# A change to a kernel

A Trainium2 kernel in raw Bass. Each change is traced through the code before it is run; then its result is given, and at the end why.

## The inputs

From the reference program:

~~~python
D_MODEL = 1024
BATCH = 1
SEQ = 512
DEPTH = 2
CTX_LEN = 256
GRID_W = 64
Q_BLOCK = 128
ROPE_THETA = 10000.0
EPS = 1e-6
HEAD_DIM = 64
N_BRANCH = 4
BRANCH_WIDTH = 4 * HEAD_DIM
MLA_HEADS = 4
MLA_Q_LORA = 192
MLA_KV_LORA = 128
MLA_NOPE = 64
MLA_ROPE = 32
MLA_V = 64
MLA_QK = MLA_NOPE + MLA_ROPE
NA_HEADS = 4
NA_ROWS = 8
NA_COLS = 16
DIFF_HEADS = 4
DIFF_DIM = 32
GQA_HEADS = 4
GQA_KV_HEADS = 2
D_FF = 4 * D_MODEL
SPLIT_SIZES = (MLA_Q_LORA, MLA_KV_LORA, MLA_ROPE,
               3 * NA_HEADS * HEAD_DIM,
               3 * DIFF_HEADS * 2 * DIFF_DIM,
               (GQA_HEADS + 2 * GQA_KV_HEADS) * HEAD_DIM,
               N_BRANCH * D_MODEL)
IN_COLS = sum(SPLIT_SIZES)
kernel_name = 'hybrid_gated_branch_dit_block'
_drawn_inputs = setup_inputs
def setup_inputs(seed: int = 0) -> dict:
    key = jax.random.key(seed)
    k = jax.random.split(key, 31)
    L, D = DEPTH, D_MODEL
    def nrm(i, shape, scale):
        return scale * jax.random.normal(k[i], shape, jnp.float32)
    def gain(i, shape):
        return 1.0 + nrm(i, shape, 0.1)
    return {
        'x': nrm(0, (BATCH, SEQ, D), 1.0),
        'c': nrm(1, (BATCH, D), 1.0),
        'ctx': nrm(2, (BATCH, CTX_LEN, D), 1.0),
        'c_ctx': nrm(3, (D,), 1.0),
        'w_ada': nrm(4, (L, D, 6 * D), 0.5 * D ** -0.5),
        'b_ada': nrm(5, (L, 6 * D), 0.02),
        'g_norm1': gain(6, (L, D)),
        'g_norm2': gain(7, (L, D)),
        'w_in': nrm(8, (L, D, IN_COLS), D ** -0.5),
        'g_mla_qa': gain(9, (L, MLA_Q_LORA)),
        'w_mla_uq': nrm(10, (L, MLA_Q_LORA, MLA_HEADS * MLA_QK), MLA_Q_LORA ** -0.5),
        'g_mla_kva': gain(11, (L, MLA_KV_LORA)),
        'w_mla_ukv': nrm(12, (L, MLA_KV_LORA, MLA_HEADS * (MLA_NOPE + MLA_V)), MLA_KV_LORA ** -0.5),
        'g_mla_q': gain(13, (L, MLA_QK)),
        'g_mla_k': gain(14, (L, MLA_QK)),
        'g_na_q': gain(15, (L, HEAD_DIM)),
        'g_na_k': gain(16, (L, HEAD_DIM)),
        'na_rpb': nrm(17, (L, NA_HEADS, 2 * NA_ROWS - 1, 2 * NA_COLS - 1), 0.02),
        'g_diff_q': gain(18, (L, DIFF_DIM)),
        'g_diff_k': gain(19, (L, DIFF_DIM)),
        'diff_lq1': nrm(20, (L, DIFF_DIM), 0.1),
        'diff_lk1': nrm(21, (L, DIFF_DIM), 0.1),
        'diff_lq2': nrm(22, (L, DIFF_DIM), 0.1),
        'diff_lk2': nrm(23, (L, DIFF_DIM), 0.1),
        'g_diff_sub': gain(24, (L, 2 * DIFF_DIM)),
        'g_gqa_q': gain(25, (L, HEAD_DIM)),
        'g_gqa_k': gain(26, (L, HEAD_DIM)),
        'w_branch': nrm(27, (L, N_BRANCH, BRANCH_WIDTH, D), BRANCH_WIDTH ** -0.5),
        'w_out': nrm(28, (L, D, D), D ** -0.5),
        'w_up': nrm(29, (L, D, D_FF), D ** -0.5),
        'w_down': nrm(30, (L, D_FF, D), D_FF ** -0.5),
    }
def setup_inputs(seed=0):
    import zlib
    import numpy as np
    out = dict(_drawn_inputs(seed))
    spreads = {}
    factors = {'g_norm1': 3.587,
     'g_mla_qa': 8.0,
     'g_mla_kva': 8.0,
     'g_mla_q': 8.0,
     'g_mla_k': 8.0,
     'g_na_q': 8.0,
     'g_na_k': 8.0,
     'na_rpb': 8.0,
     'g_diff_q': 8.0,
     'g_diff_k': 8.0,
     'diff_lq1': 8.0,
     'diff_lk1': 8.0,
     'diff_lq2': 8.0,
     'diff_lk2': 8.0,
     'g_diff_sub': 3.187,
     'g_gqa_q': 8.0,
     'g_gqa_k': 8.0}
    for name, (base, spread) in spreads.items():
        noise = np.random.default_rng([zlib.crc32(name.encode()), seed]).standard_normal(out[name].shape)
        drawn = base * np.exp(spread * noise) if base else spread * noise
        out[name] = __import__('jax').numpy.asarray(drawn.astype(out[name].dtype))
    for name, factor in factors.items():
        out[name] = (out[name] * factor).astype(out[name].dtype)
    return out
~~~

## The kernel

This version passes the check below. Parts that the changes do not touch are left out, as marked.

~~~python
import math
from contextlib import ExitStack
import numpy as np
import concourse.bass as bass
from concourse import mybir
D, DEPTH, S, C = 1024, 2, 512, 256
T = S + C
P = 128
KT = D // P
GW, GR = 64, S // 64
HD, NH = 64, 4
QL, KVL, RD, NOPE, QK = 192, 128, 32, 64, 96
# ... lines 13 to 20 left out
CQ, NAQ, DQ, GQ, CKV, KR, NAK, NAV, DK, DV, GK, GV = np.cumsum(
    [0, 192, 256, 256, 256, 128, 32, 256, 256, 256, 256, 128]).tolist()
MLO = NAK
NZ, NP4, NO, NM = 20, 32, 8, 64
# ... lines 25 to 41 left out
def program(nc, a, out):
# ... lines 43 to 45 left out
    with ctx:
        sem = lambda name: ctx.enter_context(nc.semaphore(name))
        persistent = lambda name, shape, dt=f32: ctx.enter_context(nc.sbuf_tensor(name, shape, dt))
        x_sb = persistent("x_sb", [P, KT, T])
# ... lines 50 to 54 left out
        rstd = persistent("rstd", [P, T])
        ident = persistent("ident", [P, P])
        ones = persistent("ones", [P, P])
        eps_sb = persistent("eps_sb", [P, 1])
# ... lines 59 to 61 left out
        b_sb = persistent("b_sb", [P, DEPTH, ADAN])
        gn_sb = persistent("gn_sb", [P, DEPTH, 2, KT])
        mod = persistent("mod", [P, DEPTH, ADAN, 2])
        nscale = persistent("nscale", [P, DEPTH, 2, KT, 2])
# ... lines 66 to 73 left out
        KB = 1024
        Z_END = NT * ZC * 4
        F1 = Z_END
        Y0 = F1 + 2 * KT * T * 4
        A0 = (nc.sbuf_usable_end - (Y0 + 25 * KB)) // 64 * 64
        assert nc.sbuf_base <= A0
        at = lambda name, off, shape, dt=f32: nc.alloc_sbuf_tensor_at(name, shape, dt, offset=A0 + off)
        z = at("z", 0, [P, NT, ZC])
# ... lines 82 to 88 stand in the diff
        n_b = at("n_b", Y0 + 6 * KB, [P, 2, T])
        r_sb = at("r_sb", Y0, [P, 2, T])
        q_sb = at("q_sb", Y0 + 6 * KB, [P, 2, T])
        tmp_z = [at("tmp_z0", Y0, [P, NT, 256]), at("tmp_z1", Y0 + 6 * KB, [P, NT, 256])]
        ss_z = at("ss_z", Y0 + 12 * KB, [P, 256])
        ukv_sb = at("ukv_sb", Y0 + 13 * KB, [P, 512])
        uq_sb = at("uq_sb", Y0 + 15 * KB, [P, 2, 384])
        rope_sb = at("rope_sb", Y0 + 18 * KB, [P, NTL, 192])
        small = at("small", Y0 + 21 * KB, [P, SM])
        A_ = F1
        cT = at("cT", A_ + 9 * KB, [P, 3, T])
        mlaq = at("mlaq", A_ + 24 * KB, [P, NT, 384])
        mlak = at("mlak", A_ + 33 * KB, [P, NT, 384])
        mlav = at("mlav", A_ + 42 * KB, [P, NT, 256])
        QT = at("QT", A_, [P, 2, T])
        KTr = at("KTr", A_ + 6 * KB, [P, 4, T])
        QTm = at("QTm", A_, [P, 4, T])
        KTm = at("KTm", A_ + 12 * KB, [P, 4, T])
        na_T = at("na_T", A_ + 18 * KB, [P, NH, 384])
        na_tab = ada_w[:, 0, :]
        na_mask = at("na_mask", Y0 + 13 * KB, [P, 896])
        Pp = [at("Pp0", Y0, [P, T]), at("Pp1", Y0 + 3 * KB, [P, T])]
        Pq = [at("Pq0", A_ + 18 * KB, [P, T]), at("Pq1", A_ + 21 * KB, [P, T])]
        PTs = at("PTs", Y0 + 6 * KB, [P, 2, T])
        ps = ctx.enter_context(nc.psum_tensor("ps", [P, 8, 512], f32))
        flat = ps[:, :, :].rearrange("p b c -> p (b c)")
        ada_ps = ps[:, 7, :]
        const_in = sem("const_in")
        late_in = sem("late_in")
        na_in = sem("na_in")
        w_in = [sem("w_in0"), sem("w_in1")]
        w_rounded = sem("w_rounded")
        w_ready = sem("w_ready")
        w_used = sem("w_used")
        x_in = sem("x_in")
        ada_first = [sem(f"ada_first{j}") for j in range(4)]
        ada_step = sem("ada_step")
        ada_summed = sem("ada_summed")
        ada_in = [sem("ada_in0"), sem("ada_in1")]
# ... lines 128 to 134 stand in the diff
        piece_t = sem("piece_t")
        piece_c, piece_a = sem("piece_c"), sem("piece_a")
        up_done, up_copied = sem("up_done"), sem("up_copied")
        s_ready, max_ready, exp_done = sem("s_ready"), sem("max_ready"), sem("exp_done")
        diff_done = sem("diff_done")
        pt_ready, pt_copied = sem("pt_ready"), sem("pt_copied")
        o_ready, o_done = sem("o_ready"), sem("o_done")
        ot_ready, ot_hi, ot_lo = sem("ot_ready"), sem("ot_hi"), sem("ot_lo")
        bank_free = sem("bank_free")
        sig_ready = sem("sig_ready")
        y_hi, y_ready = sem("y_hi"), sem("y_ready")
        a_hi, a_ready = sem("a_hi"), sem("a_ready")
        c_sig, c_ready, lam_e = sem("c_sig"), sem("c_ready"), sem("lam_e")
        lat_sums, lat_roots, lat_inv, lat_prepared = sem("lat_sums"), sem("lat_roots"), sem("lat_inv"), sem("lat_prepared")
        sub_sums, sub_roots, sub_inv, sub_prepared = sem("sub_sums"), sem("sub_roots"), sem("sub_inv"), sem("sub_prepared")
        rows_prepared = sem("rows_prepared")
        relu_ready, gated = sem("relu_ready"), sem("gated")
        lam_s, pool_step = sem("lam_s"), sem("pool_step")
        out_done = sem("out_done")
        block = ctx.enter_context(nc.Block())
        segs = lambda l: [(0, S), (S, C)] if l == 0 else [(0, S)]
        both = [(0, S), (S, C)]
# ... lines 157 to 180 left out
        units = {l: {b: [(h, t) for h in HEADS[b] for t in TILE_ORDER[l]] for b in BR} for l in range(DEPTH)}
        nmaps = {b: 2 if is_diff(b) else 1 for b in BR}
        diff_base = lambda l, b: sum(len(units[k]["diff0"]) * 2 for k in range(l)) + (len(units[l]["diff0"]) if b == "diff1" else 0)
        def unit_base(l, b):
            u = m = 0
            for k in range(DEPTH):
# ... lines 187 to 203 left out
        def up_pieces(l):
            return [(z, col, w, n, [(cT[0:w, i, :], None)]) for i, (col, w, n) in
                    enumerate(((CQ, P, ntq(l)), (CQ + P, 64, ntq(l)), (CKV, P, NT)))]
# ... lines 207 to 237 left out
        NSTEP = NP4 + NO + NM
        up_list = lambda l: [("q", t) for t in range(ntq(l))] + [("kv", t) for t in range(NT)]
        up_base = lambda l: sum(len(up_list(k)) for k in range(l))
        h_base = lambda l: l * 3 * KT
        std_seen = lambda l: 2 + 4 * l
        ADA_STEPS = (1, 3, 5, 9, 11, 13)
        LAST_PHASE = 1 + 4 * DEPTH
# ... lines 245 to 251 stand in the diff
            phase[me] += 1
            for other in PH:
                if other != me:
                    eng.wait_ge(PH[other], phase[me])
# ... lines 256 to 262 left out
        def rope(e, link, src, c0, heads, stride, d, tab, tmp):
# ... lines 264 to 271 left out
            cos = rope_sb[:, :, tab:tab + d].unsqueeze(2).to_broadcast([P, NTL, heads, d])
            link(e.tensor_tensor(v, v, cos, ALU.mult))
            link(e.tensor_tensor(v, v, w, ALU.add))
        @block.sync
# ... lines 276 to 286 stand in the diff
                sp.dma_start(w_raw[:, k, 0:width], src).then_inc(w_in[k], 16)
            for l in range(DEPTH):
                c0 = CH0(l)
# ... lines 290 to 292 left out
                with sp.Fori(0, KT) as m:
                    for b in range(4):
                        load(m * 4 + (c0 + b), a["wp"][l * NP4 + 4 * m + b], WMAX, b % 2)
                c0 += NP4
                for j in range(NO):
                    load(c0 + j, a["wo"][l * NO + j], KT * P, j % 2)
                c0 += NO
                with sp.Fori(0, 4) as q:
                    for j in range(16):
                        load(q * 16 + (c0 + j), a["wm"][l * NM + 16 * q + j], KT * P, j % 2)
            sp.wait_ge(dve_phase, LAST_PHASE)
            sp.dma_start(out, x_sb[:, :, 0:S]).then_inc(out_done, 16)
            sp.wait_ge(out_done, 16)
        @block.gpsimd
        def _(pool):
            chain = [0]
            def link(ins):
                chain[0] += 1
                ins.then_inc(pool_step, 1)
                pool.wait_ge(pool_step, chain[0])
            def sums(src, c0, heads, d, nt, tmp, ss):
# ... lines 314 to 318 left out
                while n % 2 == 0:
                    n = n // 2
                    link(nc.gpsimd.tensor_tensor(w[:, :, :, 0:n], w[:, :, :, 0:n], w[:, :, :, n:2 * n], ALU.add))
                for i in range(1, n):
                    link(nc.gpsimd.tensor_tensor(w[:, :, :, 0:1], w[:, :, :, 0:1], w[:, :, :, i:i + 1], ALU.add))
                link(nc.gpsimd.tensor_scalar(ss, w[:, :, :, 0], 1.0 / d, EPS, ALU.mult, ALU.add))
# ... lines 325 to 328 left out
            for l in range(DEPTH):
# ... lines 330 to 336 left out
                square = z[:, :, CQ:CQ + QL]
                sums(z, GK, 2, HD, NT, square, ss_m[:, 48:60])
                for src, o, nt in ((mlaq, 0, nq), (mlak, 24, NT)):
                    ss = ss_m[:, o:o + 4 * nt].rearrange("p (t h) -> p t h", h=NH)
                    for j in range(2):
                        sums(src, 2 * QK * j, 2, QK, nt, square, ss[:, :, 2 * j:2 * j + 2])
# ... lines 343 to 359 left out
                with pool.Fori(1, KT) as m:
                    for b in range(4):
                        low(m * 4 + (c0 + b), WMAX, b)
                c0 += NP4
                for j in range(NO):
                    low(c0 + j, KT * P, j % SLOTS)
                c0 += NO
                with pool.Fori(0, 4) as q:
                    for j in range(16):
                        low(q * 16 + (c0 + j), KT * P, j % SLOTS)
        def residual(l, part, m, sg, p):
            for i, (t0, tn) in enumerate(sg):
                ins = nc.vector.scalar_tensor_tensor(
                    x_sb[:, m, t0:t0 + tn], ps[:, 3 * p + 2 * i, 0:tn], mod[:, l, part * KT + m, i:i + 1],
                    x_sb[:, m, t0:t0 + tn], ALU.mult, ALU.add)
            ins.then_inc(bank_free, 1)
        @block.scalar
        def _(act):
            chain = [0]
            def link(ins):
                chain[0] += 1
                ins.then_inc(act_step, 1)
                act.wait_ge(act_step, chain[0])
            def high(c, width, k, first=False):
                act.wait_ge(w_in[k % 2], (c // 2) * 16 + 16 if isinstance(c, int) else c * 8 + (16 - 8 * (k % 2)))
# ... lines 385 to 404 stand in the diff
                        act.wait_ge(h_ready, n * KT + kt - 1)
                    for v, (t0, tn) in enumerate(sg):
                        ins = nc.scalar.activation(n_a[:, kt % 2, t0:t0 + tn], n_b[:, kt % 2, t0:t0 + tn], ACT.Identity,
                                                   bias=mod[:, l, (3 * which) * KT + kt, v:v + 1],
                                                   scale=nscale[:, l, which, kt, v:v + 1])
                        if v < len(sg) - 1:
                            continue
                        link(ins)
                    tt = sg[-1][0] + sg[-1][1]
                    nc.scalar.activation(dst[:, 0, kt, 0:tt], n_a[:, kt % 2, 0:tt], ACT.Copy).then_inc(modded, 1)
# ... lines 415 to 430 stand in the diff
                        s0 = ss_off[p[0]]
                        s1 = s0 + (ntq(l) if p[5] else NT) * p[2]
                        ins = nc.scalar.activation(ss_z[:, s0:s1], ss_z[:, s0:s1], ACT.Sqrt)
                    ins.then_inc(rt_ready, 1)
                for g in range(5):
                    n = zt(l, g)
                    for tt in range(n):
                        if tt == 3 and g in (2, 4):
                            roots(g // 2 - 1)
                        if tt == n - 2:
# ... lines 441 to 443 left out
                        k = zbase(l, g) + tt
                        act.wait_ge(z_prod, k + 1)
                        nc.scalar.activation(z[:, tt, g * ZG:(g + 1) * ZG], ps[:, k % 4, 0:ZG],
# ... lines 447 to 449 left out
                def copy_pieces(todo, base):
                    for i, (src, col, w, n, dsts) in enumerate(todo):
# ... lines 452 to 455 left out
                        for dst, keep in dsts:
                            ins = nc.scalar.activation(dst[:, 0:n * P], piece, ACT.Copy,
                                                       scale=1.0 if keep is None else keep)
# ... lines 459 to 464 left out
                for b in BR:
                    ub, mb = unit_base(l, b)
                    us = units[l][b]
                    def exps(u):
# ... lines 469 to 472 left out
                        for mp in range(nmaps[b]):
                            m = u * nmaps[b] + mp
                            act.wait_ge(max_ready, mb + m + 1)
                            dst = (Pq if mp else Pp)[u % 2]
                            s = flat[:, S_BANK[m % 2] * 512:S_BANK[m % 2] * 512 + T]
                            e = (ub + u) % 8
                            W = P * len(kts)
                            if b == "na" and t < NTL:
                                L = W - C
                                nc.scalar.activation(dst[:, 0:L], dst[:, 0:L], ACT.Exp, bias=nmax[:, e, 0, 0:1],
                                                     accum_out=rsum[:, e, 0, 0:1])
                                nc.scalar.activation(dst[:, L:W], s[:, 512:512 + C], ACT.Exp, bias=nmax[:, e, 0, 0:1],
                                                     accum_out=rsum[:, e, 0, 1:2]).then_inc(exp_done, 1)
                            else:
                                nc.scalar.activation(dst[:, 0:W], s[:, 0:W], ACT.Exp, bias=nmax[:, e, mp, 0:1],
# ... lines 488 to 496 left out
                    for u in range(len(us)):
# ... lines 498 to 500 left out
                        if u == ROOT_UNIT and b == "na":
                            act.wait_ge(lat_sums, l + 1)
                            for s0, s1 in ((0, 4 * ntq(l)), (24, 60)):
                                ins = nc.scalar.activation(ss_m[:, s0:s1], ss_m[:, s0:s1], ACT.Sqrt)
                            ins.then_inc(lat_roots, 1)
                        if u == ROOT_UNIT and b == "gqa":
                            act.wait_ge(sub_sums, l + 1)
                            nc.scalar.activation(ss_z[:, 0:4 * ntq(l)], ss_z[:, 0:4 * ntq(l)], ACT.Sqrt).then_inc(sub_roots, 1)
                    if b != BR[-1]:
                        nb = BR[BR.index(b) + 1]
                        copy_pieces(pieces(l, nb), piece_base(l, nb))
                for i in range(8):
                    act.wait_ge(ot_ready, l * 8 + i + 1)
                    tn = ntq(l) * P
# ... lines 515 to 521 stand in the diff
                    for n in range(2):
                        act.dma_start(ada_w[:, n, :], a["w_ada"][ADA0 + n]).then_inc(ada_in[n], 16)
                with act.Fori(0, KT) as m:
                    for bb in range(4):
                        act.wait_ge(w_used, m * 4 + (cb + bb + 1))
                        p = bb % 2
                        for i, (t0, tn) in enumerate(sg):
                            ins = nc.scalar.activation(sig[:, p, t0:t0 + tn],
                                                       ps[:, 3 * p, 0:tn] if i == 0 else ps[:, 3 * p + 2, 0:tn], ACT.Sigmoid)
                        ins.then_inc(sig_ready, 1)
                        high(m * 4 + (cb + bb + 4), WMAX, bb)
                        if ada_on and bb % 2 == 1:
                            act.wait_ge(ada_summed, m * 2 + (2 + bb // 2 + 1))
                            for i in range(2):
                                act.dma_start(ada_w[:, i, :], a["w_ada"][m * 4 + (ADA0 + bb + 1 + i)]).then_inc(ada_in[i], 16)
                barrier(act, "act")
                tt = sg[-1][0] + sg[-1][1]
# ... lines 539 to 548 stand in the diff
                        c = q * 16 + (cb + j)
                        act.wait_ge(w_used, c + 1)
                        if j < 8:
                            p = j % 2
                            for i, (t0, tn) in enumerate(sg):
                                ins = nc.scalar.activation(r_sb[:, p, t0:t0 + tn],
                                                           ps[:, 3 * p + 2 * i, 0:tn], ACT.Relu)
                            ins.then_inc(relu_ready, 1)
                            act.wait_ge(relu_ready, q * 8 + (l * 32 + j + 1))
                            nc.scalar.activation(act0[:, 0, j, 0:tt], r_sb[:, p, 0:tt], ACT.Square).then_inc(a_hi, 1)
                        if not last:
                            high(c + 4, KT * P, j % SLOTS)
                        elif j < 12:
# ... lines 562 to 567 stand in the diff
                            for i in range(2):
                                act.dma_start(ada_w[:, i, :], a["w_ada"][q * 12 + (ADAN + 2 * n + 2 + i)]).then_inc(ada_in[i], 16)
                with act.Fori(0, 3) as q:
                    quarter(q, False)
                quarter(3, True)
                barrier(act, "act")
        @block.vector
        def _(dve):
            chain = [0]
            def link(ins):
                chain[0] += 1
                ins.then_inc(dve_step, 1)
                dve.wait_ge(dve_step, chain[0])
            tt_op = nc.vector.tensor_tensor
            def row_products(w, acc, n, count):
                for kt in range(KT):
                    for v in range(2):
# ... lines 585 to 588 left out
                        else:
                            dve.wait_ge(ada_step, count + (2 * kt + v - 1))
                            ins = nc.vector.scalar_tensor_tensor(o, wk, csilu[:, kt, v:v + 1], o, ALU.mult, ALU.add)
                        ins.then_inc(ada_summed if (kt, v) == (KT - 1, 1) else ada_step, 1)
            def take_mod(l, j0, j1):
                src = ada_ps[:, l * 2 * ADAN + 2 * j0:l * 2 * ADAN + 2 * j1].rearrange("p (j v) -> p j v", v=2)
                link(tt_op(mod[:, l, j0:j1, :], src, b_sb[:, l, j0:j1].unsqueeze(2).to_broadcast([P, j1 - j0, 2]), ALU.add))
            def take_scale(l, which):
                j0 = (3 * which + 1) * KT
# ... lines 598 to 610 stand in the diff
                    tt_op(n_b[:, kt % 2, 0:tt], x_sb[:, kt, 0:tt], rstd[:, 0:tt], ALU.mult).then_inc(normed, 1)
                times(0)
                for kt in range(KT):
                    if kt + 1 < KT:
                        times(kt + 1)
                    dve.wait_ge(modded, n * KT + kt + 1)
                    tt_op(dst[:, 1, kt, 0:tt], n_a[:, kt % 2, 0:tt], dst[:, 0, kt, 0:tt].bitcast(f32),
                          ALU.subtract).then_inc(h_ready, 1)
                norm_no["dve"] += 1
            def sums(src, c0, heads, d, nt, tmp, ss):
                v = src[:, 0:nt, c0:c0 + heads * d]
                w = tmp[:, 0:nt, 0:heads * d]
                link(tt_op(w, v, v, ALU.mult))
                link(nc.vector.tensor_reduce(ss, w.rearrange("p t (h d) -> p t h d", d=d), AX.X, ALU.add))
                return nc.vector.tensor_scalar(ss, ss, 1.0 / d, EPS, ALU.mult, ALU.add)
            def inverse(ss, mul):
                link(nc.vector.reciprocal(ss, ss))
                if mul != 1.0:
                    link(nc.vector.tensor_scalar(ss, ss, mul, None, ALU.mult))
            nc.vector.memset(ones[:], 1.0)
# ... lines 631 to 635 left out
            ins = nc.vector.memset(eps_sb[:], EPS)
            link(ins)
            dve.drain().then_inc(bank_free, 2)
            dve.wait_ge(c_sig, 1)
            dve.wait_ge(const_in, 16 * 4)
            tt_op(csilu[:], c_sb[:], csig[:], ALU.mult).then_inc(c_ready, 1)
            dve.wait_ge(c_ready, 1)
# ... lines 643 to 648 stand in the diff
            barrier(dve, "dve")
# ... lines 650 to 656 stand in the diff
                        src, col, w, n, dsts = todo[i]
                        dve.wait_ge(piece_t, base + i + 1)
                        piece = flat[0:w, S_BANK[0] * 512:S_BANK[0] * 512 + n * P]
                        for dst, keep in dsts:
                            if keep is None:
                                ins = nc.vector.tensor_copy(dst[:, 0:n * P], piece)
                            else:
                                ins = nc.vector.tensor_scalar(dst[:, 0:n * P], piece, keep, None, ALU.mult)
# ... lines 665 to 688 left out
                for i, (u, v) in enumerate((("lq1", "lk1"), ("lq2", "lk2"))):
                    u, v = GO[u][0], GO[v][0]
                    link(tt_op(lam_p[:, i, :], small[:, u:u + DD], small[:, v:v + DD], ALU.mult))
                    ins = nc.vector.tensor_reduce(lam_t[:, i:i + 1], lam_p[:, i, :], AX.X, ALU.add)
                ins.then_inc(lam_s, 1)
                copy_pieces(up_pieces(l), piece_base(l, "up"), 0, 3)
                for i in range(len(up_list(l))):
# ... lines 696 to 698 left out
                    if kind == "q":
                        nc.vector.tensor_copy(mlaq[:, t, :], ps[:, bank, 0:384]).then_inc(up_copied, 1)
                    else:
                        nc.vector.tensor_copy(mlak[:, t, :].rearrange("p (h d) -> p h d", d=QK)[:, :, 0:NOPE],
                                              ps[:, bank, 0:256].rearrange("p (h d) -> p h d", d=NOPE))
                        nc.vector.tensor_copy(mlak[:, t, :].rearrange("p (h d) -> p h d", d=QK)[:, :, NOPE:QK],
                                              z[:, t, KR:KR + RD].unsqueeze(1).to_broadcast([P, NH, RD]))
                        nc.vector.tensor_copy(mlav[:, t, :], ps[:, bank, 256:512]).then_inc(up_copied, 1)
                dve.wait_ge(lam_e, l + 1)
                link(tt_op(neglam[:], lam_t[:, 3:4], lam_t[:, 2:3], ALU.subtract))
                link(nc.vector.tensor_scalar(neglam[:], neglam[:], -lam_init, None, ALU.add))
                copy_pieces(pieces(l, "na"), piece_base(l, "na"), 0, 4)
                dve.wait_ge(na_in, 32 * (l + 1))
                for b in BR:
# ... lines 713 to 741 left out
                    def combine(u):
# ... lines 743 to 745 left out
                        link(nc.vector.reciprocal(rinv[:, e, :], rsum[:, e, :, 0]))
                        link(nc.vector.scalar_tensor_tensor(rinv[:, e, 1:2], rinv[:, e, 1:2], neglam[:, 0:1],
                                                            rsum[:, e, 0, 0:1], ALU.mult, ALU.mult))
                        nc.vector.scalar_tensor_tensor(Pp[u % 2][:, 0:W], Pq[u % 2][:, 0:W], rinv[:, e, 1:2],
                                                       Pp[u % 2][:, 0:W], ALU.mult, ALU.add).then_inc(diff_done, 1)
                    def outputs(u):
                        h, t = us[u]
                        e = (ub + u) % 8
                        if not is_diff(b):
                            dve.wait_ge(exp_done, mb + u + 1)
                            if b == "na" and t < NTL:
                                link(tt_op(rsum[:, e, 0, 0:1], rsum[:, e, 0, 0:1], rsum[:, e, 0, 1:2], ALU.add))
                            link(nc.vector.reciprocal(rinv[:, e, 0:1], rsum[:, e, 0, 0:1]))
                        dve.wait_ge(o_ready, ub + u + 1)
                        nc.vector.tensor_scalar(o_dest(b, h, t), ps[:, O_BANK + u % 2, 0:HD],
# ... lines 761 to 765 left out
                    for u in range(len(us)):
# ... lines 767 to 775 left out
                        if u == ROOT_UNIT + 1 and b == "na":
                            dve.wait_ge(lat_roots, l + 1)
                            link(nc.vector.reciprocal(ss_m[:, 0:4 * ntq(l)], ss_m[:, 0:4 * ntq(l)]))
                            link(nc.vector.tensor_scalar(ss_m[:, 0:4 * ntq(l)], ss_m[:, 0:4 * ntq(l)], QK ** -0.5, None, ALU.mult))
                            nc.vector.reciprocal(ss_m[:, 24:60], ss_m[:, 24:60]).then_inc(lat_inv, 1)
                        if u == ROOT_UNIT + 1 and b == "gqa":
                            dve.wait_ge(sub_roots, l + 1)
                            link(nc.vector.reciprocal(ss_z[:, 0:4 * ntq(l)], ss_z[:, 0:4 * ntq(l)]))
# ... lines 784 to 788 left out
                for i in range(8):
                    dve.wait_ge(ot_hi, l * 8 + i + 1)
                    tn = ntq(l) * P
# ... lines 792 to 798 stand in the diff
                        p = bb % 2
                        dve.wait_ge(sig_ready, m * 4 + (l * NP4 + bb + 1))
                        for i, (t0, tn) in enumerate(sg):
                            src = ps[:, 3 * p + 1, 0:tn] if i == 0 else ps[:, 3 * p + 2, C:2 * C]
                            dst = y_sb[:, m, t0:t0 + tn] if bb == 0 else sig[:, p, t0:t0 + tn]
                            ins = tt_op(dst, sig[:, p, t0:t0 + tn], src, ALU.mult)
                        tt = sg[-1][0] + sg[-1][1]
                        if bb:
                            ins.then_inc(gated, 1)
                            dve.wait_ge(gated, m * 3 + (l * 24 + bb))
                            ins = tt_op(y_sb[:, m, 0:tt], y_sb[:, m, 0:tt], sig[:, p, 0:tt], ALU.add)
                        ins.then_inc(bank_free, 1)
                        dve.wait_ge(bank_free, m * 4 + (fb + bb + 1))
# ... lines 812 to 816 left out
                if l == 0:
                    dve.wait_ge(ada_used, NP4 // 2)
# ... lines 819 to 821 left out
                fb += NP4
                for kt in range(KT):
                    dve.wait_ge(y_hi, l * KT + kt + 1)
                    tt_op(act0[:, 1, kt, 0:tt], y_sb[:, kt, 0:tt], act0[:, 0, kt, 0:tt].bitcast(f32),
                          ALU.subtract).then_inc(y_ready, 1)
# ... lines 827 to 837 stand in the diff
                            tt_op(q_sb[:, j % 2, 0:tt], r_sb[:, j % 2, 0:tt], r_sb[:, j % 2, 0:tt], ALU.mult).then_inc(bank_free, 1)
                            dve.wait_ge(bank_free, q * 16 + (fb + j + 1))
                            tt_op(act0[:, 1, j, 0:tt], q_sb[:, j % 2, 0:tt], act0[:, 0, j, 0:tt].bitcast(f32),
                                  ALU.subtract).then_inc(a_ready, 1)
                        else:
                            dve.wait_ge(w_used, q * 16 + (cb + j + 1))
                            residual(l, 5, j - 8, sg, j % 2)
                            dve.wait_ge(bank_free, q * 16 + (fb + j + 1))
                        if l == 0 and j in ADA_STEPS:
                            n = ADA_STEPS.index(j)
                            for i in range(2):
# ... lines 849 to 856 stand in the diff
                    take_scale(1, 0)
                    take_scale(1, 1)
                barrier(dve, "dve")
# ... lines 860 to 875 stand in the diff
                        before(i)
                    for n, (w, h) in enumerate(((w_hi, 0), (w_hi, 1), (w_lo, 0))):
                        for o, (t0, tn) in zip(outs, sg):
                            ins = mm(o[:, 0:tn], w[:, slot, kt * P:kt * P + P], act_t[:, h, act_kt + i, t0:t0 + tn],
                                     start=i == 0 and n == 0, stop=i == len(kts) - 1 and n == 2)
                return ins
            def column_sums(acc, n, col):
                for i in range(n):
                    for v in range(2):
                        ins = mm(col(2 * i + v), acc[:, v, i * P:(i + 1) * P], ones[:, 0:1], start=True, stop=True)
                return ins
# ... lines 887 to 903 stand in the diff
                        for k in (zbase(l, g) + tt, zbase(l, g) + tt + 1):
                            if g == 0 and tt == 0:
                                pe.wait_ge(std_ready, std_seen(l))
                            if k >= 4:
                                pe.wait_ge(z_copied, k - 3)
                        for kt in range(KT):
                            if tt == 0 and kt % 2 == 0:
                                pe.wait_ge(w_ready, c0 + 4 * g + kt // 2 + 1)
                            if g == 0 and tt == 0:
                                pe.wait_ge(h_ready, h_base(l) + kt + 1)
                            slot, w0 = (4 * g + kt // 2) % SLOTS, (kt % 2) * ZG
                            for ti in (tt, tt + 1):
                                k = zbase(l, g) + ti
                                for i, (h, w) in enumerate(((0, w_hi), (1, w_hi), (0, w_lo))):
                                    ins = mm(ps[:, k % 4, 0:ZG], act1[:, h, kt, ti * P:ti * P + P], w[:, slot, w0:w0 + ZG],
# ... lines 919 to 921 left out
                            if tt == n - 2 and kt % 2 == 1:
# ... lines 923 to 946 left out
                for i, piece in enumerate(up_pieces(l)):
                    transpose_piece(i, piece, bases("up"), 0)
                wait_pieces("up")
                for i, (kind, t) in enumerate(up_list(l)):
# ... lines 951 to 953 left out
                    if kind == "q":
                        mm(ps[:, bank, 0:384], cT[:, 0, t * P:t * P + P], uq_sb[:, 0, :], start=True, stop=False)
                        ins = mm(ps[:, bank, 0:384], cT[0:64, 1, t * P:t * P + P], uq_sb[0:64, 1, :], start=False, stop=True)
# ... lines 957 to 1032 left out
                cb, fb = c0 + NZ, 2 + l * NSTEP
                def h_rows(base):
                    return lambda kt: pe.wait_ge(h_ready, h_base(l) + base * KT + kt + 1)
                with pe.Fori(0, KT) as m:
                    for bb in range(4):
                        p = bb % 2
                        pe.wait_ge(w_ready, m * 4 + (cb + bb + 1))
                        pe.wait_ge(bank_free, m * 4 + (fb + bb - 1))
                        chunk_products([ps[:, 3 * p, :], ps[:, 3 * p + 2, 0:C]], bb, range(8), act0, 0, sg,
                                       h_rows(1) if bb == 0 else None)
                        chunk_products([ps[:, 3 * p + 1, :], ps[:, 3 * p + 2, C:2 * C]], bb, range(8, 10), act1, 2 * bb,
                                       sg).then_inc(w_used, 1)
                        if l == 0 and bb % 2 == 1:
                            pe.wait_ge(ada_summed, m * 2 + (2 + bb // 2 + 1))
                            column_sums(ada_acc, 2, lambda i: ada_ps[:, bass.ds(m * 8 + (2 * ADA0 + 2 * (bb - 1) + i), 1)]
                                        ).then_inc(ada_used, 1)
                barrier(pe, "pe")
                cb, fb = cb + NP4, fb + NP4
                for j in range(NO):
                    p = j % 2
                    pe.wait_ge(w_ready, cb + j + 1)
                    pe.wait_ge(bank_free, fb + j - 1)
                    def y_rows(kt):
                        pe.wait_ge(y_ready, l * KT + kt + 1)
# ... lines 1057 to 1063 stand in the diff
                        p = j % 2
                        pe.wait_ge(w_ready, q * 16 + (cb + j + 1))
                        pe.wait_ge(bank_free, q * 16 + (fb + j - 1))
                        def a_rows(kt):
                            pe.wait_ge(a_ready, q * 8 + (l * 32 + kt + 1))
                        chunk_products([ps[:, 3 * p, :], ps[:, 3 * p + 2, :]], j % SLOTS, range(8),
                                       act1 if j < 8 else act0, 0, sg, a_rows if j == 8 else h_rows(2) if j == 0 else None).then_inc(w_used, 1)
                        if l == 0 and j - 2 in ADA_STEPS:
                            n = ADA_STEPS.index(j - 2)
                            pe.wait_ge(ada_summed, q * 6 + (2 + NP4 // 2 + n + 1))
                            column_sums(ada_acc, 2, lambda i: ada_ps[:, bass.ds(q * 24 + (2 * ADAN + 4 * n + i), 1)]
                                        ).then_inc(ada_used, 1)
                barrier(pe, "pe")
def kernel(x, c, ctx, c_ctx, w_ada, b_ada, g_norm1, g_norm2, w_in, g_mla_qa, w_mla_uq, g_mla_kva, w_mla_ukv,
# ... lines 1078 to 1081 left out
    L = DEPTH
# ... lines 1083 to 1085 left out
    arrays = {"xT": np.ascontiguousarray(feature(tokens).transpose(0, 2, 1)),
# ... lines 1087 to 1107 left out
    arrays["wp"] = np.concatenate([gates, wb], -1).reshape(L * NP4, P, WMAX)
    arrays["wo"] = tiles(np.asarray(w_out), P).reshape(L * NO, P, KT * P)
# ... lines 1110 to 1144 left out
    ins = {"in_" + k: v for k, v in arrays.items()}
# ... lines 1146 to 1149 left out
~~~

## The check

Each version is built for the chip and then run in the instruction-level simulator with its race detector on. The run must end, and the outputs must be finite and agree with the reference within bounds. A version can fail by a data race, a semaphore race, a deadlock, NaN or inf, wrong values, a read of memory that it has not written, or a refusal by the build. The simulator fills memory that was never written with NaN and refuses most reads of bytes that still belong to an earlier tile.

## Change 1, to the kernel above

~~~diff
--- before.py
+++ after.py
@@ -82,7 +82,7 @@
         act0 = at("act0", 0, [P, 2, KT, T], f32r)
         act1 = at("act1", F1, [P, 2, KT, T], f32r)
         ada_init = at("ada_init", 0, [P, ADA0, KT * P])
-        ada_acc0 = at("ada_acc0", Y0, [P, 2, KT * P])
+        ada_acc0 = at("ada_acc0", Y0 + 6 * KB, [P, 2, KT * P])
         sig = at("sig", 48 * KB, [P, 2, T])
         y_sb = at("y_sb", Y0, [P, KT, T])
         n_a = at("n_a", Y0, [P, 2, T])
@@ -128,7 +128,9 @@
         ada_used = sem("ada_used")
         pe_phase, act_phase, dve_phase = sem("pe_phase"), sem("act_phase"), sem("dve_phase")
         act_step, dve_step = sem("act_step"), sem("dve_step")
-        sq_ready, ssq_done = sem("sq_ready"), sem("ssq_done")
+        sq_ready = sem("sq_ready")
+        sq_added = sem("sq_added")
+        ssq_done = sem("ssq_done")
         std_ready, normed, modded, h_ready = sem("std_ready"), sem("normed"), sem("modded"), sem("h_ready")
         z_prod, z_copied = sem("z_prod"), sem("z_copied")
         ss_ready, rt_ready = sem("ss_ready"), sem("rt_ready")
@@ -245,7 +247,8 @@
         n_up = lambda l: up_base(l) + len(up_list(l))
         ROOT_UNIT = 12
         phase = {"pe": 0, "act": 0, "dve": 0}
-        norm_no, norm_f = {"act": 0, "dve": 0}, {"act": 0, "dve": 0, "pe": 0}
+        norm_no = {"act": 0, "dve": 0}
+        stat_base = lambda f: (KT * f, (KT - 1) * f)
         PH = {"pe": pe_phase, "act": act_phase, "dve": dve_phase}
         def barrier(eng, me):
             eng.drain().then_inc(PH[me], 1)
@@ -276,11 +279,12 @@
         def _(sp):
             for dst, src in ((c_sb, a["cT"]), (b_sb, a["b_ada"]), (gn_sb, a["gn"]), (ident, a["ident"])):
                 sp.dma_start(dst[:], src).then_inc(const_in, 16)
-            for j in (0, 2, 1, 3):
+            for j in (2, 0, 3, 1):
+                if j == 1:
+                    sp.dma_start(x_sb[:], a["xT"]).then_inc(x_in, 16)
                 n = ADA0 // 4
                 sp.dma_start(ada_init[:, j * n:(j + 1) * n, :],
                              a["w_ada"][j * n:(j + 1) * n].rearrange("j p n -> p j n")).then_inc(ada_first[j], 16)
-            sp.dma_start(x_sb[:], a["xT"]).then_inc(x_in, 16)
             def load(c, src, width, k):
                 if not isinstance(c, int) or c >= 2:
                     sp.wait_ge(w_ready, c - 1)
@@ -385,20 +389,18 @@
                 if not first:
                     act.wait_ge(w_used, c - 3)
                 nc.scalar.activation(w_hi[:, k, 0:width], w_raw[:, k % 2, 0:width], ACT.Copy).then_inc(w_rounded, 1)
-            def norm(l, which, dst, sg, fresh):
+            def square(f, kt, tt):
+                if kt >= 3:
+                    act.wait_ge(sq_added, stat_base(f)[1] + kt - 2)
+                nc.scalar.activation(n_a[:, kt % 2, 0:tt] if kt else rstd[:, 0:tt], x_sb[:, kt, 0:tt],
+                                     ACT.Square).then_inc(sq_ready, 1)
+            def roots_of_sums(f, sg):
+                act.wait_ge(ssq_done, f + 1)
+                for i, (t0, tn) in enumerate(sg):
+                    nc.scalar.activation(rstd[:, t0:t0 + tn], ps[:, i, 0:tn], ACT.Sqrt, bias=eps_sb[:, 0:1],
+                                         scale=1.0 / D).then_inc(std_ready, 1)
+            def norm(l, which, dst, sg):
                 n = norm_no["act"]
-                if fresh:
-                    for kt in range(KT):
-                        if kt >= 2:
-                            act.wait_ge(ssq_done, norm_f["act"] * KT + kt - 1)
-                        nc.scalar.activation(n_a[:, kt % 2, 0:sg[-1][0] + sg[-1][1]],
-                                             x_sb[:, kt, 0:sg[-1][0] + sg[-1][1]],
-                                             ACT.Square).then_inc(sq_ready, 1)
-                    norm_f["act"] += 1
-                    act.wait_ge(ssq_done, norm_f["act"] * KT)
-                    for i, (t0, tn) in enumerate(sg):
-                        nc.scalar.activation(rstd[:, t0:t0 + tn], ps[:, i, 0:tn], ACT.Sqrt, bias=eps_sb[:, 0:1],
-                                             scale=1.0 / D).then_inc(std_ready, 1)
                 for kt in range(KT):
                     act.wait_ge(normed, n * KT + kt + 1)
                     if kt >= 2:
@@ -415,16 +417,21 @@
                 norm_no["act"] += 1
             act.wait_ge(const_in, 16 * 4)
             nc.scalar.activation(csig[:], c_sb[:], ACT.Sigmoid).then_inc(c_sig, 1)
+            act.wait_ge(x_in, 16)
+            for kt in range(KT):
+                square(0, kt, T)
+            roots_of_sums(0, both)
             for c in range(SLOTS):
                 high(c, 2 * ZG, c, first=True)
-            act.wait_ge(x_in, 16)
             barrier(act, "act")
             for l in range(DEPTH):
                 sg, c0 = segs(l), CH0(l)
                 for dst, src in ((small, a["small"][l:l + 1, :].to_broadcast([P, SM])), (rope_sb, a["rope"]),
                                  (uq_sb, a["uq"][l]), (ukv_sb, a["ukv"][l])):
                     act.dma_start(dst[:], src).then_inc(late_in, 16)
-                norm(l, 0, act1, both, True)
+                if l:
+                    roots_of_sums(2 * l, both)
+                norm(l, 0, act1, both)
                 def roots(k):
                     act.wait_ge(ss_ready, l * NB + k + 1)
                     for p in (p for p in PREP if p[7] == k):
@@ -515,7 +522,7 @@
                     src = flat[:, (i % 3) * 1024:(i % 3) * 1024 + tn]
                     nc.scalar.activation(act1[:, 0, i, 0:tn], src, ACT.Copy).then_inc(ot_hi, 1)
                 barrier(act, "act")
-                norm(l, 0, act0, sg, False)
+                norm(l, 0, act0, sg)
                 s0b, cb = l * NSTEP, c0 + NZ
                 ada_on = l == 0
                 if ada_on:
@@ -539,10 +546,14 @@
                 for kt in range(KT):
                     nc.scalar.activation(act0[:, 0, kt, 0:tt], y_sb[:, kt, 0:tt], ACT.Copy).then_inc(y_hi, 1)
                 cb += NP4
+                act.wait_ge(y_ready, (l + 1) * KT)
                 for j in range(NO):
                     high(cb + j + 4, KT * P, j % SLOTS)
+                    act.wait_ge(bank_free, 2 + l * NSTEP + NP4 + j + 1)
+                    square(2 * l + 1, j, tt)
                 barrier(act, "act")
-                norm(l, 1, act1, sg, True)
+                roots_of_sums(2 * l + 1, sg)
+                norm(l, 1, act1, sg)
                 cb += NO
                 def quarter(q, last):
                     for j in range(16):
@@ -562,6 +573,9 @@
                             high(c + 4, KT * P, j % SLOTS)
                         elif l + 1 < DEPTH:
                             high(c + 4, 2 * ZG, j % SLOTS)
+                        if last and j >= 8 and l + 1 < DEPTH:
+                            act.wait_ge(bank_free, 2 + l * NSTEP + NP4 + NO + 16 * q + j + 1)
+                            square(2 * l + 2, j - 8, tt)
                         if ada_on and j - 1 in ADA_STEPS and not (last and j - 1 == ADA_STEPS[-1]):
                             n = ADA_STEPS.index(j - 1)
                             act.wait_ge(ada_summed, q * 6 + (2 + NP4 // 2 + n + 1))
@@ -598,13 +612,18 @@
                 link(nc.vector.tensor_scalar(nscale[:, l, which, :, :], mod[:, l, j0:j0 + KT, :], 1.0, None, ALU.add))
                 link(tt_op(nscale[:, l, which, :, :], nscale[:, l, which, :, :],
                            gn_sb[:, l, which, :].unsqueeze(2).to_broadcast([P, KT, 2]), ALU.mult))
-            def norm(l, which, dst, sg, fresh):
+            def add_square(f, kt, tt):
+                r, a_ = stat_base(f)
+                dve.wait_ge(sq_ready, r + kt + 1)
+                if kt >= 2:
+                    dve.wait_ge(sq_added, a_ + kt - 1)
+                tt_op(rstd[:, 0:tt], rstd[:, 0:tt], n_a[:, kt % 2, 0:tt], ALU.add).then_inc(sq_added, 1)
+            def inverse_roots(f, tt):
+                dve.wait_ge(std_ready, 2 * f + 2 if tt == T else 2 * f + 1)
+                link(nc.vector.reciprocal(rstd[:, 0:tt], rstd[:, 0:tt]))
+            def norm(l, which, dst, sg):
                 n = norm_no["dve"]
                 tt = sg[-1][0] + sg[-1][1]
-                if fresh:
-                    norm_f["dve"] += len(sg)
-                    dve.wait_ge(std_ready, norm_f["dve"])
-                    link(nc.vector.reciprocal(rstd[:, 0:tt], rstd[:, 0:tt]))
                 def times(kt):
                     if kt >= 2:
                         dve.wait_ge(modded, n * KT + kt - 1)
@@ -643,6 +662,9 @@
             for j in range(2):
                 dve.wait_ge(ada_first[2 + j], 16)
                 row_products(ada_init[:, 8 + 4 * j:12 + 4 * j, :], ada_acc0[:, :, j * 512:(j + 1) * 512], 4, 15 * j)
+            for kt in range(1, KT):
+                add_square(0, kt, T)
+            inverse_roots(0, T)
             dve.wait_ge(pe_phase, 1)
             take_mod(0, 0, ADA0)
             take_scale(0, 0)
@@ -650,7 +672,9 @@
             for l in range(DEPTH):
                 sg, c0 = segs(l), CH0(l)
                 lam_init = 0.8 - 0.6 * math.exp(-0.3 * l)
-                norm(l, 0, act1, both, True)
+                if l:
+                    inverse_roots(2 * l, T)
+                norm(l, 0, act1, both)
                 dve.wait_ge(late_in, 16 * 4 * (l + 1))
                 def copy_pieces(todo, base, i0, i1):
                     for i in range(i0, min(i1, len(todo)), 2):
@@ -792,7 +816,7 @@
                     src = flat[:, (i % 3) * 1024:(i % 3) * 1024 + tn]
                     tt_op(act1[:, 1, i, 0:tn], src, act1[:, 0, i, 0:tn].bitcast(f32), ALU.subtract).then_inc(ot_lo, 1)
                 barrier(dve, "dve")
-                norm(l, 0, act0, sg, False)
+                norm(l, 0, act0, sg)
                 fb = 2 + l * NSTEP
                 with dve.Fori(0, KT) as m:
                     for bb in range(4):
@@ -827,11 +851,15 @@
                 for j in range(NO):
                     dve.wait_ge(w_used, c0 + NZ + NP4 + j + 1)
                     residual(l, 2, j, sg, j % 2)
+                    if j >= 2:
+                        add_square(2 * l + 1, j - 1, tt)
+                add_square(2 * l + 1, KT - 1, tt)
                 fb += NO
                 barrier(dve, "dve")
-                norm(l, 1, act1, sg, True)
+                inverse_roots(2 * l + 1, tt)
+                norm(l, 1, act1, sg)
                 cb = c0 + NZ + NP4 + NO
-                def quarter(q):
+                def quarter(q, last):
                     for j in range(16):
                         if j < 8:
                             dve.wait_ge(a_hi, q * 8 + (l * 32 + j + 1))
@@ -849,8 +877,16 @@
                                 dve.wait_ge(ada_in[i], q * 96 + 16 * (NP4 // 2 + n + 1))
                             dve.wait_ge(ada_used, q * 6 + (NP4 // 2 + n))
                             row_products(ada_w, ada_acc, 2, q * 90 + (30 + 15 * (NP4 // 2) + 15 * n))
-                with dve.Fori(0, 4) as q:
-                    quarter(q)
+                        if last and j >= 10:
+                            add_square(2 * l + 2, j - 9, tt)
+                if l + 1 < DEPTH:
+                    with dve.Fori(0, 3) as q:
+                        quarter(q, False)
+                    quarter(3, True)
+                    add_square(2 * l + 2, KT - 1, tt)
+                else:
+                    with dve.Fori(0, 4) as q:
+                        quarter(q, False)
                 if l == 0:
                     dve.wait_ge(ada_used, (NP4 + ADAN) // 2)
                     take_mod(1, 0, ADAN)
@@ -860,16 +896,12 @@
         @block.tensor
         def _(pe):
             mm, tr = nc.tensor.matmul, nc.tensor.transpose
-            def norm(sg, fresh):
-                if not fresh:
-                    return
-                n = norm_f["pe"]
-                for kt in range(KT):
-                    pe.wait_ge(sq_ready, n * KT + kt + 1)
-                    for i, (t0, tn) in enumerate(sg):
-                        ins = mm(ps[:, i, 0:tn], ones[:], n_a[:, kt % 2, t0:t0 + tn], start=kt == 0, stop=kt == KT - 1)
-                    ins.then_inc(ssq_done, 1)
-                norm_f["pe"] += 1
+            def sum_squares(f, sg):
+                pe.wait_ge(sq_ready, stat_base(f + 1)[0])
+                pe.wait_ge(sq_added, stat_base(f + 1)[1])
+                for i, (t0, tn) in enumerate(sg):
+                    ins = mm(ps[:, i, 0:tn], ones[:], rstd[:, t0:t0 + tn], start=True, stop=True)
+                ins.then_inc(ssq_done, 1)
             def chunk_products(outs, slot, kts, act_t, act_kt, sg, before=None):
                 for i, kt in enumerate(kts):
                     if before:
@@ -887,17 +919,20 @@
             pe.wait_ge(const_in, 16 * 4)
             pe.wait_ge(c_ready, 1)
             for j in range(KT):
+                if j == 4:
+                    pe.wait_ge(ada_summed, 2)
+                    column_sums(ada_acc0, KT, lambda i: ada_ps[:, 2 * KT + i:2 * KT + i + 1])
+                    sum_squares(0, both)
                 if j % 4 == 0:
                     pe.wait_ge(ada_first[j // 4], 16)
                 for kt in range(KT):
                     mm(ada_ps[:, 2 * j:2 * j + 2], ada_init[:, j, kt * P:kt * P + P], csilu[:, kt, :],
                        start=kt == 0, stop=kt == KT - 1)
-            pe.wait_ge(ada_summed, 2)
-            column_sums(ada_acc0, KT, lambda i: ada_ps[:, 2 * KT + i:2 * KT + i + 1])
             barrier(pe, "pe")
             for l in range(DEPTH):
                 sg, c0 = segs(l), CH0(l)
-                norm(both, True)
+                if l:
+                    sum_squares(2 * l, both)
                 for g in range(5):
                     n = zt(l, g)
                     for tt in range(0, n, 2):
@@ -1057,7 +1092,7 @@
                     chunk_products([ps[:, 3 * p, :], ps[:, 3 * p + 2, :]], j % SLOTS, range(8), act0, 0, sg,
                                    y_rows if j == 0 else None).then_inc(w_used, 1)
                 barrier(pe, "pe")
-                norm(sg, True)
+                sum_squares(2 * l + 1, sg)
                 cb, fb = cb + NO, fb + NO
                 with pe.Fori(0, 4) as q:
                     for j in range(16):
~~~

### Trace

1. Hunks in order.
 - `ada_acc0` moves from Y0 to Y0 + 6 KB.
 - Semaphore `sq_added` is added.
 - `norm_f` is replaced by `stat_base(f) = (8f, 7f)`.
 - SP loads `ada_first` as 2, 0, 3, then `x_sb`, then 1.
 - ACT gains `square` (writes `rstd` for kt=0, else `n_a[kt%2]`) and `roots_of_sums` (banks 0 and 1 into `rstd`); `norm` loses its fresh part.
 - The ACT preamble runs statistic 0 before the weights and the barrier.
 - ACT squares are interleaved into the NO loop (f=2l+1) and the last quarter (f=2l+2).
 - DVE gains `add_square`, placed in the preamble, the NO loop and the last quarter, and `inverse_roots`; its Fori(0,4) becomes Fori(0,3) plus `quarter(3, True)` for l=0.
 - PE: eight accumulating matmuls become one ones-by-`rstd` matmul per segment; the ada column sums move to j==4.

2. Space. `n_a` is 2·768·4 = 6144 bytes, Y0 to Y0+6 KB. `ada_acc0` is 2·1024·4 = 8 KB, Y0+6 to Y0+14 KB, so the early squares miss it. It overlaps `n_b` (6 to 12 KB) and `ukv_sb` (from 13 KB). `n_b` is first written by DVE's `norm`, and `ukv_sb` by an ACT DMA, both after the phase 1 barrier, which PE signals by drain after `column_sums`. `ada_init` has 16 rows of 4 KB, 64 KB from offset 0. Y0 is 6·2400·4 + 49152 = 106752, above 65536. Clear.

3. Is the preamble ordered, with `eps_sb` now read by ACT before any barrier? DVE writes it with `link(ins)`, which waits for completion, then increments `c_ready`. PE waits `c_ready` before it can increment `ssq_done`, and ACT waits `ssq_done` ≥ 1 before Sqrt. The chain covers `eps_sb`. `ones` is written before it on DVE, ahead of `dve.drain()`, so PE's read is covered too. `x_sb` is read after `act.wait_ge(x_in, 16)`, and DVE's later reads follow ACT's barrier.

4. Can the preamble deadlock? PE does j=0..3 with `ada_first[0]`, then waits `ada_summed` 2, which DVE gives from `ada_first[2]` and `[3]`. It then waits `sq_ready` 8 and `sq_added` 7. ACT needs `x_in`, and for kt=3..7 needs `sq_added` 1..5. DVE adds kt=1 with `sq_ready` ≥ 2, up to kt=7 with ≥ 8. Next, DVE waits `std_ready` 2 before `pe_phase`; ACT supplies it from `ssq_done`, which PE gives before `ada_first[1]` and its barrier. SP's transfers there carry no waits. ACT reaches `high` later than before, but Pool and SP only wait for it, and no printed preamble step waits on `w_ready`. No cycle.

5. PSUM in the preamble. Column sums write `ada_ps` columns 16..31, each a start-and-stop group; j=4..7 then write 8..15, each opening at kt=0 and closing at kt=7. The Trainium skill's PSUM page says a first matmul clears bits over the bank, not data. No group is open when another starts, so the values stay. `sum_squares` uses banks 0 and 1, one start-and-stop matmul each, while ada uses bank 7. The z products reuse bank 0 only after `std_ready` ≥ `std_seen(0)` = 2, which ACT's two roots provide.

6. Slot reuse in a statistic. kt=0 goes to `rstd`, 1 to slot 1, 2 to slot 0, 3 to slot 1. Square 3 waits `sq_added` ≥ base+1, the add of kt=1; square 7 waits base+5, the add of kt=5. Is the `rstd` accumulation a bare same-engine read after write? For kt≥2 DVE waits `sq_added` ≥ base+kt−1, the previous add's own completion. That closes the hazard. PE waits 8(f+1) and 7(f+1): 8 and 7, 16 and 14, 24 and 21, 32 and 28, matching 8 squares and 7 adds each.

7. Root counts: f=0 gives 2, f=1 gives 4, f=2 gives 6, f=3 with one segment gives 7. `inverse_roots` asks 2, 4, 6, and for tt=512, 2·3+1 = 7. `std_seen(1)` = 6 also agrees.

8. NO loop. `n_a` lies over `y_sb`. Are its readers finished? ACT's copies precede `y_hi`; DVE's subtracts increment `y_ready`; ACT waits `(l+1)*KT`, 8 or 16, before its first square. The old `rstd` reads in `norm(l,0,act0)` were waited for through `normed`, and barriers follow. Square j waits `bank_free` 2+104l+32+j+1, exactly residual j's increment; for two segments it is on the second instruction, and the VectorE queue is strict FIFO, with output writes streaming behind each other. The kernel's gate code hands both segments over the same way; the second residual takes hundreds of cycles after the first, so the earlier segment has landed.

9. NO schedule by hand. DVE: residual 0, residual 1, residual 2 then add 1, ..., residual 7 then add 6, finally add 7. ACT square 3 needs residual 3 and add 1, the latter at DVE step 2. Square 7 needs residual 7 and add 5 from step 6. PE j=7 needs `bank_free` fb+6, residual 5, and `w_ready`; its weights for j=0..3 were rounded in the gate loop, and j=4..7 come from ACT's `high` at j=0..3. That `high` at j waits `w_in` for its chunk and, of PE's steps, step j only. The y rows do not need ACT's later work. No cycle.

10. Last quarter, l=0. `n_a` lies over `r_sb`. ACT at j=8 waits `bank_free` 2+32+8+48+9 = 99, after all eight `q_sb` multiplies that read `r_sb`; ACT's own Square reads of it precede in queue, and DVE had waited `a_hi` for them before those later increments. `x_sb[:, j-8]` is final, since this is the last of four accumulations. `rstd`'s readers in `norm(0,1,act1)` were consumed through `normed`.

11. Does the ada traffic make a cycle there? DVE at 9 sums n=3; at 10 adds kt=1 (square at ACT j=9); at 11 needs the DMA that ACT issues at j=10, after square 2, which needs residual 10 and no `sq_added`. ACT j=12 does square 4, needing add 2 from DVE step 11, then issues the DMA for step 13. Square 5 at j=13 needs residual 13, issued before DVE's row products of 13, and add 3 from step 12. Square 7 at j=15 needs add 5, step 14. Add 6 is at 15 and add 7 follows: seven adds. PE's sums at j=11, 13, 15 need only `ada_summed` from 9, 11, 13. It advances.

12. The unrolled quarter. With q=3, DVE's waits become `48+(fb+j+1)`, `288+...` and `18+...`, continuing the loop's values. tt is T on both engines at l=0; l=1 uses the plain loop. Barrier count stays 1+4·2 = 9.

13. `sum_squares` at f=1, 2, 3 follows barriers after DVE's last PSUM reads of banks 0 to 5. The MLP's first product into bank 0 waits `h_ready` from this norm, later than both roots. In `norm`, ACT overwrites `n_a` only after `ssq_done`, which follows every add. `rstd` is an f32 SBUF operand of 512 or 256 columns, like the old `n_a`. The total over kt by DVE in fp32, then over partitions by ones, is the same sum.

14. Left-out lines of the Pool preamble and the weight helpers do not decide anything found above. The riskiest new access is `square` writing `n_a` over `y_sb`, closed by `act.wait_ge(y_ready, (l + 1) * KT)`; next is the read of `x_sb` straight after the residual, closed by the `bank_free` wait. No fault was found, so the forecast is a pass.

Verdict before the run: it passes the check (chance of passing: 87 in 100).

### Result

The version passed the check.

## Why change 1 passed

A near version failed with a data race:

~~~text
RaceCondition: Single-core race (core 0)
WRITE(n_a_56) without proper synchronization with prior op WRITE(ada_acc0_53) which is DVE instruction #26, but this WRITE is only synchronized with DVE instructions through #0.
[cut]
~~~

From that version to this one:

~~~diff
--- before.py
+++ after.py
@@ -83,5 +83,5 @@
         act1 = at("act1", F1, [P, 2, KT, T], f32r)
         ada_init = at("ada_init", 0, [P, ADA0, KT * P])
-        ada_acc0 = at("ada_acc0", Y0, [P, 2, KT * P])
+        ada_acc0 = at("ada_acc0", Y0 + 6 * KB, [P, 2, KT * P])
         sig = at("sig", 48 * KB, [P, 2, T])
         y_sb = at("y_sb", Y0, [P, KT, T])
~~~

The easiest place to break is the preamble. ACT now runs `square(0, kt, T)` before its first barrier. For `kt` 1 and 2 the only wait since `const_in` is `act.wait_ge(x_in, 16)`. `if kt >= 3` holds back only the later ones. Meanwhile DVE's `row_products` writes `ada_acc0`, and nothing orders that against these two squares.

Disjoint bytes keep it right: `ada_acc0 = at("ada_acc0", Y0 + 6 * KB, [P, 2, KT * P])`. `n_a` starts at `Y0` and holds 2·768·4 = 6144 bytes, so it ends exactly where the 8192 bytes of `ada_acc0` begin.

The near version differs in that one line, with `ada_acc0` at `Y0`, so `n_a` lies wholly inside it. Its run names WRITE(n_a_56) against WRITE(ada_acc0_53), DVE instruction #26, with ACT synchronized with DVE only through #0. The ACT write is likely the `kt` 1 square, bytes 3072 to 6143; the message does not say which.

The new place overlaps `n_b`, `ss_z` (from `Y0 + 12 * KB`) and `ukv_sb`, among others, but the first printed writes of these three come after the phase 1 barrier, which PE reaches after `column_sums` has read `ada_acc0`. The rule, that overlapping writes by two engines need a wait between them, comes from the message.

On a chip. No chip run of this version is shown, and a pass in the simulator leaves that open.

The trace in hindsight. The forecast was right. Step 2 decided it, with `n_a` 6144 bytes and `ada_acc0` from Y0 + 6 KB, "so the early squares miss it"; the near version's race confirms that this offset matters. Step 2's list of overlaps is incomplete: bytes Y0 + 6 KB to Y0 + 14 KB also hold `ss_z`, `q_sb`, `tmp_z1`, `PTs` and parts of `y_sb` and `na_mask`, among others. Recounted: the `sq_ready` and `sq_added` targets 8/7 to 32/28, `std_ready` 2, 4, 6, 7, and `bank_free` 99. Step 8 rests on a guess where it says the earlier residual segment "has landed" because the second takes hundreds of cycles; the pass settles this for the checker only. Step 14 sets aside left-out Pool and weight lines unseen, and ranks `y_sb` and `x_sb` as the riskiest, though the near version broke at `ada_acc0`. The pass settles the deadlock doubts of steps 4, 9 and 11 in the simulator.

To carry over. When work is moved ahead of a barrier, list every buffer placed on the same bytes as its destination and check that each engine still using one is either waited for or sits at a disjoint byte range, added up exactly.
